# A change to a kernel

A Trainium2 kernel in Tile. Each change is traced through the code before it is run; then its result is given, and at the end why.

## The inputs

From the reference program:

~~~python
D_MODEL = 1024
BATCH = 1
SEQ = 2048
DEPTH = 1
N_ATTN_HEADS = 8
HEAD_DIM = 64
ATTN_WIDTH = N_ATTN_HEADS * HEAD_DIM
DILATED_PATTERNS = ((128, 1), (512, 4), (2048, 16))
SPAN = 128
MAX_DILATION = 16
PAD_MULT = MAX_DILATION * SPAN
LRU_WIDTH = D_MODEL // 2
N_LRU_BLOCKS = 8
LRU_BLOCK = LRU_WIDTH // N_LRU_BLOCKS
CONV_WIDTH = 4
LRU_C = 8.0
MIX_WIDTH = ATTN_WIDTH + LRU_WIDTH
IN_WIDTH = 3 * ATTN_WIDTH + 2 * LRU_WIDTH
D_FF = 4 * D_MODEL
NORM_EPS = 1e-6
kernel_name = "hybrid_dilated_attn_rglru_block"
_drawn_inputs = setup_inputs
def setup_inputs(seed: int = 0) -> dict:
    key = jax.random.key(seed)
    ks = jax.random.split(key, 20)
    f32 = jnp.float32
    def gain(k):
        return 1.0 + 0.05 * jax.random.normal(k, (DEPTH, D_MODEL), f32)
    u = jax.random.uniform(ks[10], (DEPTH, LRU_WIDTH), f32, 0.9, 0.999)
    a0 = u ** (1.0 / LRU_C)
    lru_lambda = jnp.log(a0) - jnp.log1p(-a0)
    return {
        "x": jax.random.normal(ks[0], (BATCH, SEQ, D_MODEL), f32),
        "mix_norm_pre": gain(ks[1]),
        "mix_norm_post": gain(ks[2]),
        "mlp_norm_pre": gain(ks[3]),
        "mlp_norm_post": gain(ks[4]),
        "w_in": jax.random.normal(ks[5], (DEPTH, D_MODEL, IN_WIDTH), f32) * D_MODEL ** -0.5,
        "conv_w": jax.random.normal(ks[6], (DEPTH, CONV_WIDTH, LRU_WIDTH), f32) * CONV_WIDTH ** -0.5,
        "conv_b": 0.01 * jax.random.normal(ks[7], (DEPTH, LRU_WIDTH), f32),
        "w_rgate": jax.random.normal(ks[8], (DEPTH, N_LRU_BLOCKS, LRU_BLOCK, LRU_BLOCK), f32) * LRU_BLOCK ** -0.5,
        "b_rgate": 0.01 * jax.random.normal(ks[9], (DEPTH, LRU_WIDTH), f32),
        "w_igate": jax.random.normal(ks[11], (DEPTH, N_LRU_BLOCKS, LRU_BLOCK, LRU_BLOCK), f32) * LRU_BLOCK ** -0.5,
        "b_igate": 0.01 * jax.random.normal(ks[12], (DEPTH, LRU_WIDTH), f32),
        "lru_lambda": lru_lambda,
        "w_out": jax.random.normal(ks[13], (DEPTH, MIX_WIDTH, D_MODEL), f32) * MIX_WIDTH ** -0.5,
        "w_ff_in": jax.random.normal(ks[14], (DEPTH, D_MODEL, D_FF), f32) * D_MODEL ** -0.5,
        "w_ff_out": jax.random.normal(ks[15], (DEPTH, D_FF, D_MODEL), f32) * D_FF ** -0.5,
    }
def setup_inputs(seed=0):
    import zlib
    import numpy as np
    out = dict(_drawn_inputs(seed))
    spreads = {}
    factors = {'b_rgate': 30.511, 'b_igate': 23.993}
    for name, (base, spread) in spreads.items():
        noise = np.random.default_rng([zlib.crc32(name.encode()), seed]).standard_normal(out[name].shape)
        drawn = base * np.exp(spread * noise) if base else spread * noise
        out[name] = __import__('jax').numpy.asarray(drawn.astype(out[name].dtype))
    for name, factor in factors.items():
        out[name] = (out[name] * factor).astype(out[name].dtype)
    return out
~~~

## The kernel

This version passes the check below. Parts that the changes do not touch are left out, as marked.

~~~python
import collections
import contextlib
import numpy as np
import concourse.bass as bass
import concourse.tile as tile
from concourse import mybir
F32 = mybir.dt.float32
F32R = mybir.dt.float32r
AF = mybir.ActivationFunctionType
ALU = mybir.AluOpType
PSUM = bass.MemoryType.PSUM
DRAM = bass.MemoryType.DRAM
P = 128
S = 2048
D = 1024
KT = D // P
TB = 512
NTB = S // TB
HD = 64
# ... lines 20 to 22 left out
HT = 1024
FT = DFF // P
FC = 2
NC = 4
MR = P // NC
NBH = HT // TB
NQH = HT // P
SQ2PI = 0.7978845608028654
EPS = 1e-6
NEG = -1.0e30
def f32(ap):
    return ap.bitcast(F32)
# ... lines 35 to 38 left out
def split(nc, hi, lo, src, lo_eng=None):
    return (nc.scalar.copy(out=hi, in_=src),
            (lo_eng or nc.vector).tensor_tensor(out=lo, in0=src, in1=f32(hi), op=ALU.subtract))
def rsqrt_mean(nc, pool, ss, k, name, eps, e=None):
# ... lines 43 to 56 left out
    if e is None:
        v.scalar_tensor_tensor(out=r, in0=t, scalar=1.5, in1=r0, op0=ALU.add, op1=ALU.mult)
    else:
        v.tensor_scalar(out=t, in0=t, scalar1=1.5, scalar2=None, op0=ALU.add)
        v.tensor_tensor(out=r, in0=t, in1=r0, op=ALU.mult)
    return r
def sumsq(nc, p, acc, src, name):
    junk = p.tile([P, src.shape[-1]], mybir.dt.bfloat16, tag="junk", bufs=1, name=f"junk_{name}")
    nc.scalar.activation(out=junk, in_=src, func=AF.Square, accum_out=acc)
class Project:
    def __init__(self, tc, p, pa, pl, bank, cst, scr, x, xT, g1, w_in):
        self.tc, self.nc, self.p, self.pa, self.bank, self.cst, self.scr = tc, tc.nc, p, pa, bank, cst, scr
        self.x, self.xT, self.w_in, self.pl, self.norm = x, xT, w_in, pl, {}
        self.h, self.bc, self.lo, self.due = [None] * NBH, [None] * NBH, tc.nc.gpsimd, []
        self.g1 = p.tile([P, KT], F32, tag="g1", name="g1_sb")
        self.g1_d = g1
    def load_w(self, hf, ct, lo_eng=None, px=None):
        nc, p = self.nc, px or self.p
        hi = p.tile([P, KT, P], F32R, tag="wH", bufs=4 if px else 2, name=f"wH{hf}_{ct}")
        lo = p.tile([P, KT, P], F32R, tag="wL", bufs=4 if px else 2, name=f"wL{hf}_{ct}")
        for half in range(2):
# ... lines 78 to 84 stand in the diff
        hi = p.tile([P, KT, P], F32R, tag="wH", bufs=4, name=f"wH0_{ct}")
        lo = p.tile([P, KT, P], F32R, tag="wL", bufs=4, name=f"wL0_{ct}")
        raws = [p.tile([P, KT // 2, P], F32, tag="wraw", bufs=6, name=f"wraw0_{ct}_{i}") for i in range(2)]
        jobs = list(START)
        def weights(k):
            while jobs and jobs[0][0] <= k:
                _, k0, k1 = jobs.pop(0)
                raw = raws[k0 // (KT // 2)][:, k0 % (KT // 2):k0 % (KT // 2) + k1 - k0, :]
                nc.sync.dma_start(out=raw, in_=self.w_in[ct, :, k0:k1, :])
                split(nc, hi[:, k0:k1, :], lo[:, k0:k1, :], raw)
        self.load_x(0, px, weights)
        return hi, lo
    def load_norm(self, tb, px=None):
# ... lines 98 to 101 left out
        ss = p.tile([P, 2, n], F32, tag="ss", bufs=2, name=f"ss{tb}")
        for j in range(n):
            for i in range(parts):
                if px:
                    t = px.tile([P, D], F32, tag="xn", bufs=4, name=f"xn{tb}_{j}")
                else:
                    t = self.pa.tile([P, TB], F32, tag="t512", bufs=3, name=f"xn{tb}_{j}_{i}")
                nc.sync.dma_start(out=t, in_=self.x[tb * TB + j * P:tb * TB + (j + 1) * P, i * w:(i + 1) * w])
                nc.scalar.activation(out=t, in_=t, func=AF.Square, accum_out=ss[:, i, j:j + 1])
        if parts == 2:
            nc.vector.tensor_tensor(out=ss[:, 0, :], in0=ss[:, 0, :], in1=ss[:, 1, :], op=ALU.add)
        self.norm[tb] = rsqrt_mean(nc, p, ss[:, 0, :], n, f"x{tb}", self.cst["eps"], nc.gpsimd if px else None)
# ... lines 114 to 122 stand in the diff
                raw = p.tile([P, TB], F32, tag=f"hL1_{k + SH - KT}", bufs=1, name=f"xr{tb}_{k}")
# ... lines 124 to 142 stand in the diff
        def made(j):
            dg.append((px or self.pa).tile([P, P], F32, tag="dg", bufs=2 if px else 1, name=f"dg{tb}_{j}"))
            nc.vector.tensor_scalar(out=dg[j], in0=self.cst["ident"], scalar1=r[:, j:j + 1], scalar2=None, op0=ALU.mult)
        def spread(j):
            if j == 0:
                pbc.append(self.bank("X", f"pbc{tb}"))
            nc.tensor.matmul(pbc[0][:, j * P:(j + 1) * P], self.cst["ones"], dg[j], start=True, stop=True)
            if j == TB // P - 1:
                nc.scalar.copy(out=bcast, in_=pbc[0])
        for j in range(TB // P):
            if px:
                made(j)
                spread(j)
            else:
                self.after(4 + 3 * j, lambda j=j: made(j))
                self.after(6 + 3 * j, lambda j=j: spread(j))
        self.bc[tb % NBH] = bcast
    def product(self, hf, ct, w, b, tag="P"):
        hi, lo = w
        pe = self.nc.tensor
        z = self.bank(tag, f"z{hf}_{ct}_{b}")
        for k in range(KT):
            hh, hl = self.h[b][k]
            pe.matmul(z, hi[:, k, :], hh, start=(k == 0), stop=False)
            pe.matmul(z, hi[:, k, :], hl, start=False, stop=False)
            pe.matmul(z, lo[:, k, :], hh, start=False, stop=(k == KT - 1))
            yield z
    def stored(self, kind, hf, pr, b, z):
        nc, p, scr = self.nc, self.p, self.scr
        v, pe = nc.vector, nc.tensor
        n = f"{hf}_{kind}{pr}_{b}"
        cs = slice(b * TB, (b + 1) * TB)
        zn = self.pa.tile([P, TB], F32, tag="t512", bufs=3, name=f"zn{n}")
        if kind == "q":
            v.scalar_tensor_tensor(out=zn, in0=z, scalar=HD ** -0.5, in1=self.bc[b], op0=ALU.mult, op1=ALU.mult)
        else:
            v.tensor_tensor(out=zn, in0=z, in1=self.bc[b], op=ALU.mult)
# ... lines 180 to 190 stand in the diff
            for j in range(TB // P):
# ... lines 192 to 203 stand in the diff
        now = [d for d in self.due if d[0] <= 0]
        self.due = [d for d in self.due if d[0] > 0]
        for _, fn in now:
            fn()
    def stream(self, jobs, between):
        first = {"q": 0, "k": 4, "v": 8, "x": 12, "g": 16}
        jobs = [(int(t[0]), [(t[i], int(t[i + 1])) for i in range(1, len(t), 2)]) for t in jobs.split()]
        tiles = [(hf, kind, i) for hf, ts in jobs for kind, i in ts]
        loaded = {}
        def load():
            if tiles:
                hf, kind, i = tiles.pop(0)
                loaded[hf, kind, i] = self.load_w(hf, first[kind] + i)
        load()
        for hf, ts in jobs:
            for b in range(NBH):
                for kind, i in ts:
                    if b == 0:
                        load()
                    between(hf, kind, i, b)
                    for n, last in enumerate(self.product(hf, first[kind] + i, loaded[hf, kind, i], b)):
                        self.passed()
                        if n < KT - 1:
                            yield
                    if kind in "qkv":
                        self.stored(kind, hf, i, b, last)
                    elif kind == "x":
                        self.convolved(hf, i, b, last, 10)
                    else:
                        self.gated(hf, i, b, last)
                    yield
        while self.due:
            self.passed()
    def recurrent_consts(self, conv_w, conv_b, w_r, b_r, w_i, b_i, lam):
        nc, p = self.nc, self.pl
        v, s, g = nc.vector, nc.scalar, nc.gpsimd
        self.cw = p.tile([P, 4, 4], F32, tag="cw", name="cw")
        nc.gpsimd.dma_start(out=self.cw, in_=conv_w)
        vec = self.vec = {}
        for nm, a in (("cb", conv_b), ("br", b_r), ("bi", b_i), ("lam", lam)):
            vec[nm] = p.tile([P, 4], F32, tag=f"vec_{nm}", name=f"vec_{nm}")
# ... lines 245 to 252 left out
        nl, ab, e, q, q2, hs = [sp[:, i] for i in range(6)]
# ... lines 254 to 266 left out
        self.ncs = p.tile([P, 4], F32, tag="ncs", name="ncs")
        self.pcs = p.tile([P, 4], F32, tag="pcs", name="pcs")
# ... lines 269 to 272 left out
        self.xc, self.open = {}, {}
        self.tail = p.tile([P, 4, 3], F32, tag="tail", name="tail")
        v.memset(self.tail, 0.0)
        self.state = p.tile([P, 4], F32, tag="state", name="state")
        v.memset(self.state, 0.0)
    def begin(self, w, px):
# ... lines 279 to 282 left out
        def followed(c, b, wait):
            self.convolved(0, c, b, z["x", c, b], wait, px)
# ... lines 285 to 295 left out
        self.after(5, first)
        product("x", 0, 1, "P")
        product("g", 0, 1, "P")
        self.after(3, second)
# ... lines 300 to 303 left out
    def convolved(self, hf, c, b, zx, wait, px=None):
        nc, p = self.nc, px if px and c % 2 else self.pl
        v, s = nc.vector, nc.scalar
        n = f"{hf}_{c}_{b}"
# ... lines 308 to 321 stand in the diff
        v, s, pe = nc.vector, nc.scalar, nc.tensor
# ... lines 323 to 353 stand in the diff
        n = f"{hf}_{c}_{b}"
# ... lines 355 to 372 stand in the diff
    nc = tc.nc
    v, s, g, pe = nc.vector, nc.scalar, nc.gpsimd, nc.tensor
    ident = cst["ident"]
    NK = (hf + 1) * HT
    NX = 2 * (hf + 1)
# ... lines 378 to 383 left out
    def transpose_split(blocks, dst_h, dst_l, name):
# ... lines 385 to 387 left out
        split(nc, dst_h, dst_l, t[:, 0:len(blocks) * P])
# ... lines 389 to 395 left out
        tags, bufs, n = (("thA", "tlA"), 1, n) if part == "A" else (("thB", "tlB"), 2, n)
        return [p.tile([P, (8 if hf else n) * P], F32R, tag=t, bufs=bufs, name=f"{t}{hf}") for t in tags]
    def fold(dst, o, pat, **kw):
        t = p.tile([HD, TB], F32, tag="fold", bufs=1, name="fold")
        s.copy(out=t, in_=o[HD:P, :])
        v.tensor_tensor(out=dst, in0=o[0:HD, :].rearrange(pat, **kw), in1=t.rearrange(pat, **kw), op=ALU.add)
    def softmax_rows(st, u, cols, sp, sm, parts, mask, name):
        neg = p.tile([P, len(parts)], F32, tag="neg", bufs=4, name=f"neg{name}")
        for j, (c0, w) in enumerate(parts):
            v.tensor_tensor_reduce(out=sm[:, c0:c0 + w], in0=sp[:, c0:c0 + w], in1=mask[:, mask.shape[-1] - w:],
                                   scale=1.0, scalar=-3.0e38, op0=ALU.add, op1=ALU.max,
# ... lines 407 to 412 left out
        def exps(parts=list(parts)):
            for j, (c0, w) in enumerate(parts):
                s.activation(out=sm[:, c0:c0 + w], in_=sm[:, c0:c0 + w], func=AF.Exp, bias=neg[:, j:j + 1],
                             accum_out=st[:, 1, u, cols[j]:cols[j] + 1])
# ... lines 417 to 423 stand in the diff
        else:
            kh, kl = [p.tile([P, NK], F32R, tag=f"k{x}", bufs=2, name=f"k{x}{n_}") for x in "hl"]
        vb = p.tile([P, NX * NC, P], F32R, tag="vb", bufs=1 + hf, name=f"vb{n_}")
        qa = (pw or p).tile([P, HT], F32R, tag="w" if hf else "qa", bufs=WB if hf else 1, name=f"qa{n_}")
        yield qs, kh, kl, vb, qa
        nc.sync.dma_start(out=f32(qs), in_=f32(scr["q"][hf][pr][u].rearrange("a c t -> c a t")))
        def by_runs():
            for i in range(NBH):
                v.tensor_copy(out=qa[:, i * TB:(i + 1) * TB].rearrange("p (n c m) -> p n c m", c=NC, m=MR), in_=runs(qs)[:, i])
        yield
        for a, t in ((0, kh), (1, kl)):
# ... lines 435 to 446 stand in the diff
        na = pj.tile([P, HT], F32, tag="na", bufs=2, name=f"na{n_}")
        nb = pj.tile([P, HT], F32, tag="nb", bufs=1 + hf, name=f"nb{n_}")
        return st, na, nb
    def values_a(pr):
        n_ = f"{hf}_{pr}"
        va = p.tile([P, NQH + hf, 2 * P], F32R, tag="va", bufs=1, name=f"va{n_}")
        if hf:
            nc.sync.dma_start(out=f32(va[:, 0, :]), in_=f32(scr["v"][0][pr][TB:HT, :].rearrange("(c n m) d -> c m n d", c=NC, m=MR)[:, :, 3]))
        for c in range(NC):
            cs = slice(c * MR, (c + 1) * MR)
            for i in range(NBH):
                t0 = i * TB + c * P
                (g if hf else nc.sync).dma_start(out=f32(va[cs, hf + 4 * i:hf + 4 * i + 4, :]),
                                                 in_=f32(scr["v"][hf][pr][t0:t0 + P, :].rearrange("(n m) d -> m n d", m=MR)))
        return va
    def units(pr):
# ... lines 463 to 466 left out
        def head(u):
            def get(rest=True):
                pair_env()
                if u not in env:
                    env["l", u] = head_loads(pr, u)
                    env[u] = next(env["l", u])
                for _ in env["l", u]:
                    if not rest:
                        break
                else:
                    if "va" not in env:
                        env["va"] = values_a(pr)
                return env[u]
            return get
        def part_a(u, b):
# ... lines 482 to 485 left out
            def scores(b2):
# ... lines 487 to 492 left out
                for j in range(2):
# ... lines 494 to 499 left out
                    dst = sp[:, c0:c0 + w].rearrange("p (n c m) -> p n c m", c=NC, m=MR)
# ... lines 501 to 510 left out
            def turn(b2):
                if "p" not in loc:
                    loc["p"] = probs("A", 8)
                th, tl = loc["p"]
                sm, s0 = loc[b2]
                ts = slice(4 * b2 * P + s0, 4 * (b2 + 1) * P)
                transpose_split([sm[:, i:i + P] for i in range(s0, TB, P)], th[:, ts], tl[:, ts], f"{n_}_{b}_{b2}")
            def values():
                th, tl = loc["p"]
# ... lines 520 to 523 left out
                for i, (kb, c0, c1) in enumerate(keys):
                    j = c0 // (2 * P)
                    dst = o[:, j * P:j * P + c1 - c0]
                    for x in (th, tl):
# ... lines 528 to 533 stand in the diff
            n_ = f"{hf}_{2 * pr + u}"
            row = slice(u * HD, (u + 1) * HD)
            get, loc = head(u), {}
            slots = [(x, i) for x in range(NX) for i in range(2) if x <= 2 * hf + i]
# ... lines 538 to 542 left out
            def scores(i):
                qs, kh, kl, vb, qa = get()
# ... lines 545 to 555 left out
                dst = sp[:, c0:c0 + w].rearrange("p (x m) -> p x m", m=P)
# ... lines 557 to 660 left out
GB = 6
SB = 4
BANKS = {"P": 2, "X": 1, "B": 2, "T": 2, "O": 1}
RINGS = {"A": "PPX", "C": "TTO"}
class Shared:
# ... lines 666 to 668 left out
        return self.px.tile(list(shape), F32, tag="r", bufs=RB, name=name)
    def w(self, name, shape=(P, D)):
        return self.px.tile(list(shape), F32, tag="w", bufs=WB, name=name)
    def pair(self, name, shape):
        return [self.pg.tile(list(shape), F32R, tag=f"f{x}", bufs=GB, name=f"{name}{x}") for x in "HL"]
    def s(self, name, shape, dt=F32):
# ... lines 675 to 681 stand in the diff
        wo[k] = [p.tile([P, D], F32R, tag=f"wo{x}{k}", name=f"wo{x}{hf}_{k}") for x in "HL"]
    for k in order:
        hi, lo = wo[k]
        between()
        with tc.issue_after(cst["load"].ins) if hf else contextlib.nullcontext():
# ... lines 687 to 693 stand in the diff
        self.nc, self.st = nc, p.tile([P, 7], F32, tag="nm", bufs=bufs, name=f"nm_{name}")
        self.first, self.second = self.st[:, 0:1], self.st[:, 1:2]
    def half(self):
        e, st = self.nc.vector, self.st
        e.tensor_scalar(out=st[:, 2:3], in0=self.first, scalar1=1.0 / D, scalar2=EPS, op0=ALU.mult, op1=ALU.add)
        e.tensor_scalar(out=st[:, 3:4], in0=st[:, 2:3], scalar1=-0.5, scalar2=None, op0=ALU.mult)
    def full(self):
        v, st = self.nc.vector, self.st
        ss, c, h, r = self.second, st[:, 4:5], st[:, 5:6], st[:, 6:7]
        self.root = self.nc.scalar.activation(out=c, in_=ss, func=AF.Sqrt, scale=1.0 / D, bias=st[:, 2:3])
        v.tensor_scalar(out=h, in0=ss, scalar1=-0.5 / D, scalar2=st[:, 3:4], op0=ALU.mult, op1=ALU.add)
        v.reciprocal(out=c, in_=c)
        v.scalar_tensor_tensor(out=h, in0=c, scalar=h, in1=c, op0=ALU.mult, op1=ALU.mult)
        v.scalar_tensor_tensor(out=r, in0=h, scalar=1.5, in1=c, op0=ALU.add, op1=ALU.mult)
        return r
def mix_columns(nc, sh, scr, hf, order, t):
    mx = {}
    for g0 in range(0, KT, 4):
        n = f"{hf}_{t}_{g0}"
        hi, lo = sh.pair(f"m{n}", (P, 4, P))
        k0 = order[g0]
# ... lines 715 to 721 left out
        self.nc, self.sh, self.p, self.scr, self.hf, self.wo, self.order, self.x = tc.nc, sh, p, scr, hf, wo, order, x
        self.ahead = self.load(0)
        self.gb = []
        for n, src in (("2", g2), ("3", g3)):
# ... lines 726 to 729 left out
        pe, order = self.nc.tensor, self.order
        o = self.sh.bank("AC"[i], f"m{self.hf}_{t}_{i}")
        ds = slice(i * TB, (i + 1) * TB)
# ... lines 733 to 738 left out
    def load(self, t):
        tt = self.hf * NQH + t
        xt = self.sh.w(f"xt{tt}")
        self.nc.sync.dma_start(out=xt, in_=self.x[tt * P:(tt + 1) * P, :])
        return xt
# ... lines 744 to 748 left out
        half = [slice(i * TB, (i + 1) * TB) for i in range(2)]
# ... lines 750 to 752 left out
        x2 = sh.w(f"x2_{tt}")
# ... lines 754 to 758 left out
        for i, ds in enumerate(half):
# ... lines 760 to 767 left out
        for i, ds in enumerate(half):
# ... lines 769 to 786 left out
        self.nc, self.sh, self.hf, self.H = nc, sh, hf, {}
# ... lines 788 to 793 left out
    def split(self, b, src, cs, e=None):
        return split(self.nc, self.H[b][0][:, :, cs], self.H[b][1][:, :, cs], src[:, :, cs], lo_eng=e)
# ... lines 796 to 798 left out
        th, c = divmod(t, TB // P)
        cs = slice(c * P, (c + 1) * P)
# ... lines 801 to 818 left out
    def sums(self, e, cs):
        (b11, t3), (b21, _) = self.R
        e.tensor_tensor(out=b11[:, :, cs], in0=t3[:, :, cs], in1=b11[:, :, cs], op=ALU.add)
        e.tensor_tensor(out=b21[:, :, cs], in0=b21[:, :, cs], in1=b11[:, :, cs], op=ALU.subtract)
    def late(self, b):
        (t2, _), (t4, b22) = self.R
# ... lines 825 to 841 left out
        raw = []
        f = {}
        def load(f):
            if hf and j < 2:
                return None, None
            t = place[j] if f == 0 and j < 2 else sh.w(f"w1r{n}_{f}", (P, KT, P))
            nc.sync.dma_start(out=t, in_=w1[2 * j + f])
            return t[:, 0:KH], t[:, KH:KT]
# ... lines 850 to 899 left out
        s.copy(out=z11, in_=a)
# ... lines 901 to 904 left out
        s.copy(out=z12, in_=a)
# ... lines 906 to 908 left out
        s.copy(out=z22, in_=a)
# ... lines 910 to 953 left out
    order = ORDER2[hf]
    m_at = {m: i for i, m in enumerate(order)}
    left, right = slice(0, TB), slice(TB, D)
    def factors(m, j):
        parts = load(m, j)
        for hi, lo in parts:
            split_there(nc, hi, lo)
        return [*parts[0], *parts[1]]
    def load(m, j):
        n = f"{hf}_{m}_{j}"
        at = j if hf else (m_at[m] * NJ + j) % 4
        parts = []
        for x, src in (("a", scr["a"][hf][j][:, SCR[m]]),
                       ("b", scr["w2"][j][:, plain[m]] if m in plain else scr["b"][j][:, SCR_B[m]])):
            if at < GB // 2:
                hi, lo = sh.pair(f"{x}{n}", (P, TB))
            elif at < (GB + SB // 2) // 2:
                hi, lo = [sh.s(f"{x}{n}{y}", (P, TB), F32R) for y in "HL"]
            else:
                hi, lo = [p.tile([P, TB], F32R, tag="e", bufs=4 * NJ - 2 * GB - SB, name=f"{x}{n}{y}") for y in "HL"]
            with tc.issue_after(cst["load"].ins) if "load" in cst else contextlib.nullcontext():
                cst["load"] = nc.sync.dma_start(out=f32(lo), in_=src)
            parts.append((hi, lo))
        return parts
# ... lines 978 to 984 left out
        lo, hi = y[t], y[n4 + t]
        dst = {1: lo[:, left], 2: lo[:, left], 6: hi[:, left], 4: hi[:, left], 7: hi[:, right], 5: hi[:, right],
               3: lo[:, right]}[m]
# ... lines 988 to 992 left out
        g4b.append(p.tile([P, D], F32, tag="g4b", name=f"g4b{hf}"))
# ... lines 994 to 996 left out
        x2 = sh.w(f"x2e{tt}")
# ... lines 998 to 1020 left out
        for ds in (left, right):
# ... lines 1022 to 1027 left out
        x2 = load_x2(tt)
# ... lines 1029 to 1037 left out
        for ds in (left, right):
            v.scalar_tensor_tensor(out=y[t][:, ds], in0=y[t][:, ds], scalar=r, in1=x2[:, ds], op0=ALU.mult, op1=ALU.add)
            nc.sync.dma_start(out=out[tt // NC, tt % NC][:, ds], in_=y[t][:, ds])
    g4b, banks = [], {}
    if hf == 0:
        sets = [(m, j) for m in order for j in range(NJ)]
        made, jobs = {}, []
# ... lines 1045 to 1121 left out
def interleave(units, rest, begin, gaps, pause=0):
    ends = []
# ... lines 1124 to 1133 left out
    for pr in range(NP):
        parts, ending, load = units(pr)
# ... lines 1136 to 1139 left out
    for _ in range(8):
# ... lines 1141 to 1145 left out
    for k, (_, turn, values, ending) in enumerate(todo):
# ... lines 1147 to 1183 left out
NJ = FT // 2
KH = KT // 2
ORDER2 = (1, 6, 5, 3, 2, 7, 4), (1, 2, 6, 7, 5, 4, 3)
START = ((0, 0, 2), (1, 2, 4), (3, 4, 8))
def trunk(tc, x, xT, g1, g2, g3, g4, w_in, conv_w, conv_b, w_r, b_r, w_i, b_i, lam, w_out, w1, w2,
# ... lines 1189 to 1191 left out
    def sb(name, side):
        return tc.tile_pool(name=name, bufs=1, side=side, reuse_waits="tile")
    def pp(name, side):
        return tc.tile_pool(name=name, bufs=1, side=side, space=PSUM, reuse_waits="tile")
    order = [4, 5, 6, 7, 0, 1, 2, 3]
    with (
        tc.tile_pool(name="cst", bufs=1, side="left") as c,
        tc.tile_pool(name="scr", bufs=1, space=DRAM) as d,
    ):
        cst = {}
        cst["ident"] = c.tile([P, P], F32, name="ident")
        nc.gpsimd.dma_start(out=cst["ident"], in_=ident_d)
        cst["sel"] = c.tile([P, NC + MR], F32, name="sel")
        nc.gpsimd.dma_start(out=cst["sel"], in_=sel_d)
        cst["ones"] = c.tile([P, P], F32, name="ones")
        nc.vector.memset(cst["ones"], 1.0)
        cst["eps"] = c.tile([P, 1], F32, name="eps")
# ... lines 1209 to 1213 left out
        scr = {
# ... lines 1215 to 1218 left out
            "mix": [d.tile([KT, P, HT], F32, name=f"smix{hf}") for hf in range(2)],
            "x2": [d.tile([P, D], F32, name=f"sx2{i}") for i in range(S // P)],
            "a": [[d.tile([P, 7, TB], F32, name=f"sa{hf}_{j}") for j in range(NJ)] for hf in range(2)],
            "b": [d.tile([P, 4, TB], F32, name=f"sb{j}") for j in range(NJ)],
            "w2": [d.tile([P, 3, TB], F32, name=f"sw2{j}") for j in range(NJ)],
            "f": {(j, m): d.tile([2, P, TB], F32, name=f"sf{j}_{m}") for j in AHEAD for m in AHEAD[j]},
            "wout": [d.tile([P, D], F32, name=f"swo{k}") for k in range(KT)],
        }
        per = contextlib.ExitStack()
        banks = per.enter_context(pp("banks", "left"))
        turn = collections.Counter()
        def bank(tag, name):
            if tag in RINGS:
                turn[tag] += 1
# ... lines 1233 to 1240 stand in the diff
            lst = contextlib.ExitStack()
            pl = lst.enter_context(sb("lru", "left"))
            pj = Project(tc, p1, p1a, pl, bank, cst, scr, x, xT, g1, w_in)
            pj.recurrent_consts(conv_w, conv_b, w_r, b_r, w_i, b_i, lam)
            xst = contextlib.ExitStack()
            px = xst.enter_context(sb("x0", "right"))
            w = {12: pj.load_start(12, px)}
            w[16] = pj.load_w(0, 16, nc.vector, px)
            w[13] = pj.load_w(0, 13, nc.vector, px)
            pj.load_norm(0, px)
            w[17] = pj.load_w(0, 17, nc.gpsimd, px)
            pj.load_x(1, px)
            pj.load_norm(1, px)
            with tc.manual_schedule(engines={mybir.EngineType.PE}):
                pj.begin(w, px)
            pj.load_norm(2, px)
            pj.load_norm(3, px)
            copies = [(scr["wout"][k], w_out[k]) for k in order]
            for j in range(NJ):
                copies += [(scr["w2"][j][:, 0], w2[2 * j][:, 0:TB]),
                           (scr["w2"][j][:, 1:3], w2[2 * j + 1].rearrange("p (a d) -> p a d", a=2))]
            def between(hf, kind, i, b):
                if (hf, kind, i, b) in NEWX:
# ... lines 1264 to 1291 stand in the diff
        sh.px = per.enter_context(sb("px", "left"))
        def half(hf, wo, mx):
            with contextlib.ExitStack() as st:
                F = Factors(nc, sh, hf, st.enter_context(sb(f"hA{hf}", "left")))
                h2 = {}
                po = st.enter_context(sb(f"op{hf}", "left"))
                with contextlib.nullcontext():
                    place = [po.tile([P, 4, TB], F32, name="place1")] if hf else [
                        po.tile([P, KT, P], F32, name=f"place0_{j}") for j in range(2)]
                    op = OutProj(tc, sh, po, scr, hf, wo, order, x, g2, g3)
                    def columns(t):
                        F.columns(cst["ident"], t, h2.pop(t))
                    for t in range(NQH):
# ... lines 1305 to 1313 left out
                    F.tiles(st.enter_context(sb(f"hB{hf}", "right")), F.LATE)
# ... lines 1315 to 1322 left out
                    made = F.done
                    for step in (1, "T2", 0, "T4", 1, "T1", 0, 1, "B22"):
                        with tc.issue_after(made[0].ins), tc.issue_after(made[1].ins):
                            if step in F.LATE:
                                made = F.late(step)
                            else:
                                next(pairs[step])
                                made = made if hf else sh.made
                end = mlp_in_rest(pairs)
                next(end)
            return end
        def run_all(steps):
            for _ in steps:
                pass
        with per, tc.manual_schedule(engines={mybir.EngineType.PE}):
            end = half(0, wo, ready)
            with sb("y0", "left") as p:
                rest = mlp_out(tc, sh, p, cst, scr, 0, w2, g4, out)
# ... lines 1341 to 1347 stand in the diff
                run_all(rest)
                with tc.issue_after(cst["load"].ins):
                    ready = [mix_columns(nc, sh, scr, 1, order, t) for t in range(2)]
            end = half(1, wo, ready)
            with sb("y1", "left") as p:
                rest = mlp_out(tc, sh, p, cst, scr, 1, w2, g4, out)
                next(rest)
# ... lines 1355 to 1365 stand in the diff
    run = np.arange(P).reshape(MR, NC).T.reshape(-1)
    dist = run[:, None] + P - np.concatenate([run, run + P])[None, :]
    mask_a = np.where((dist >= 0) & (dist <= P), 0.0, NEG).astype(np.float32)
    dist = np.arange(P)[:, None] + 3 * P - np.arange(4 * P)[None, :]
    mult = ((dist >= 0) & (dist <= P)) * 1 + ((dist >= 0) & (dist % 4 == 0))
# ... lines 1371 to 1373 left out
    return np.eye(P, dtype=np.float32), sel, mask_a, mask_b
def _layout(inp):
    a = {k: np.asarray(t) for k, t in inp.items()}
    col = lambda t, n: t.reshape(n, P).T
    blk = lambda t: t.reshape(4, 2, HD, HD).transpose(1, 2, 0, 3)
# ... lines 1379 to 1396 left out
    arrays, args = {}, []
# ... lines 1398 to 1406 left out
~~~

## The check

Each version is built for the chip and then run in the instruction-level simulator with its race detector on. The run must end, and the outputs must be finite and agree with the reference within bounds. A version can fail by a data race, a semaphore race, a deadlock, NaN or inf, wrong values, a read of memory that it has not written, or a refusal by the build. The simulator fills memory that was never written with NaN and refuses most reads of bytes that still belong to an earlier tile. Tile gives a tile its slot at its first write; tiles of one tag take their slots in the order in which the code first writes them, while other ready work may be reordered; a deadlock over slots is found when the kernel is built. The race detector takes semaphore waits and drains, with what follows from them, as order. Queue order serves between TensorE's matmuls and transposes, except in the row-tile case below; on another engine it does not order a compute instruction's write after an earlier compute instruction's read, whatever the distance. It also counts as data races, when nothing orders them, two engines on one PSUM bank and 32-partition quadrant, reads included; two matmuls from different row tiles of one tiling mode into one bank and quadrant; and two Pool instructions in which different Q7 cores both read or both write the same 16 partitions, the cores being counted from each operand's start partition. A wait on an engine's compute instruction covers its earlier compute instructions. Most reads of SBUF or PSUM bytes last written under another tensor's name are refused, padding included.

## Change 1, to the kernel above

~~~diff
--- before.py
+++ after.py
@@ -78,7 +78,11 @@
             k0 = half * (KT // 2)
             raw = (px or self.pa).tile([P, KT // 2, P], F32, tag="wraw", bufs=6 if px else 2, name=f"wraw{hf}_{ct}_{half}")
             nc.sync.dma_start(out=raw, in_=self.w_in[ct, :, k0:k0 + KT // 2, :])
-            split(nc, hi[:, k0:k0 + KT // 2, :], lo[:, k0:k0 + KT // 2, :], raw, lo_eng=lo_eng or self.lo)
+            args = hi[:, k0:k0 + KT // 2, :], lo[:, k0:k0 + KT // 2, :], raw, lo_eng or self.lo
+            if px:
+                split(nc, *args)
+            else:
+                self.split_later(8 + 2 * half, *args)
         return hi, lo
     def load_start(self, ct, px):
         nc, p = self.nc, px
@@ -114,9 +118,10 @@
     def load_x(self, tb, px=None, also=None):
         nc, p = self.nc, self.p
         cs = slice(tb * TB, (tb + 1) * TB)
-        row = []
+        row = self.h[tb % NBH] = []
         b = tb % NBH
-        for k in range(KT):
+        raws = {}
+        def load(k):
             if k < KT - SH:
                 raw = p.tile([P, TB], F32, tag=f"hL{b}_{k + SH}", bufs=1, name=f"xr{tb}_{k}")
             elif px and not b:
@@ -124,19 +129,30 @@
             elif px:
                 raw = px.tile([P, TB], F32, tag="xl", bufs=2, name=f"xr{tb}_{k}")
             else:
-                raw = self.pa.tile([P, TB], F32, tag="wraw", bufs=2, name=f"xr{tb}_{k}")
+                raw = self.pa.tile([P, TB], F32, tag="t512", bufs=3, name=f"xr{tb}_{k}")
             nc.sync.dma_start(out=raw, in_=self.xT[k, :, cs])
-            if tb == 0 and k == 0:
-                nc.sync.dma_start(out=self.g1, in_=self.g1_d)
+            raws[k] = raw
+        def upper(k):
             hi = p.tile([P, TB], F32R, tag="hH", bufs=2 * KT, name=f"hH{tb}_{k}")
             lo = p.tile([P, TB], F32R, tag=f"hL{b}_{k}", bufs=1, name=f"hL{tb}_{k}")
-            nc.scalar.activation(out=hi, in_=raw, func=AF.Identity, scale=self.g1[:, k:k + 1])
-            nc.vector.scalar_tensor_tensor(out=lo, in0=raw, scalar=self.g1[:, k:k + 1], in1=f32(hi),
+            nc.scalar.activation(out=hi, in_=raws[k], func=AF.Identity, scale=self.g1[:, k:k + 1])
+            row.append((hi, lo))
+        def lower(k):
+            hi, lo = row[k]
+            nc.vector.scalar_tensor_tensor(out=lo, in0=raws[k], scalar=self.g1[:, k:k + 1], in1=f32(hi),
                                            op0=ALU.mult, op1=ALU.subtract)
-            row.append((hi, lo))
-            if also:
-                also(k)
-        self.h[tb % NBH] = row
+        for k in range(KT):
+            if px:
+                load(k)
+                if tb == 0 and k == 0:
+                    nc.sync.dma_start(out=self.g1, in_=self.g1_d)
+                upper(k)
+                lower(k)
+                if also:
+                    also(k)
+            else:
+                for n, fn in ((k // 2, load), (5 + k, upper), (6 + k, lower)):
+                    self.after(n, lambda k=k, fn=fn: fn(k))
     def spread_norm(self, tb, px=None):
         nc, r, dg, pbc = self.nc, self.norm[tb], [], []
         bcast = self.p.tile([P, TB], F32, tag="bc", bufs=2, name=f"bc{tb}")
@@ -180,11 +196,13 @@
         if kind != "v":
             zh = self.pa.tile([P, TB], F32R, tag="zh", bufs=1, name=f"zh{n}")
             zl = self.pa.tile([P, TB], F32R, tag="zl", bufs=1, name=f"zl{n}")
-            self.cst["pool"] = split(nc, zh, zl, zn, lo_eng=self.lo)[1]
             dst = scr[kind][hf][pr]
-            for u in range(2):
-                nc.sync.dma_start(out=f32(dst[u, 0, :, cs]), in_=f32(zh[u * HD:(u + 1) * HD, :]))
-                nc.sync.dma_start(out=f32(dst[u, 1, :, cs]), in_=f32(zl[u * HD:(u + 1) * HD, :]))
+            def store(a, t):
+                for u in range(2):
+                    nc.sync.dma_start(out=f32(dst[u, a, :, cs]), in_=f32(t[u * HD:(u + 1) * HD, :]))
+            self.split_later(1, zh, zl, zn, self.lo)
+            self.after(2, lambda: store(0, zh))
+            self.after(4, lambda: store(1, zl))
             return
         def turned():
             pt = self.bank("X", f"vt{n}")
@@ -192,12 +210,15 @@
                 pe.transpose(pt[:, j * P:(j + 1) * P], zn[:, j * P:(j + 1) * P], self.cst["ident"])
             ptv = pt.rearrange("p (n h c) -> p n h c", h=2, c=HD)
             vs = self.pa.tile([P, TB // P, 2, 2, HD], F32R, tag="vst", bufs=1, name=f"vs{n}")
-            split(nc, vs[:, :, :, 0, :], vs[:, :, :, 1, :], ptv)
-            nc.sync.dma_start(out=f32(scr["v"][hf][pr][cs, :].rearrange("(n p) c -> p n c", p=P)),
-                              in_=f32(vs.rearrange("p n u a c -> p n (u a c)")))
+            self.split_later(1, vs[:, :, :, 0, :], vs[:, :, :, 1, :], ptv)
+            self.after(4, lambda: nc.sync.dma_start(out=f32(scr["v"][hf][pr][cs, :].rearrange("(n p) c -> p n c", p=P)),
+                                                    in_=f32(vs.rearrange("p n u a c -> p n (u a c)"))))
         self.after(4, turned)
     def after(self, n, fn):
         self.due.append([n, fn])
+    def split_later(self, n, hi, lo, src, lo_eng=None):
+        self.after(n, lambda: self.nc.scalar.copy(out=hi, in_=src))
+        self.after(n + 1, lambda: (lo_eng or self.nc.vector).tensor_tensor(out=lo, in0=src, in1=f32(hi), op=ALU.subtract))
     def passed(self):
         for d in self.due:
             d[0] -= 1
@@ -308,14 +329,22 @@
         xr = p.tile([P, TB + 3], F32, tag="xr", bufs=1, name=f"xr{n}")
         s.copy(out=xr[:, 0:3], in_=self.tail[:, c, :])
         v.tensor_tensor(out=in_time(xr[:, 3:TB + 3]), in0=by_residue(zx), in1=by_residue(self.bc[b]), op=ALU.mult)
-        s.copy(out=self.tail[:, c, :], in_=xr[:, TB:TB + 3])
         xc = p.tile([P, TB], F32, tag="xc", bufs=2 if p is self.pl else 1, name=f"xc{n}")
-        s.activation(out=xc, in_=xr[:, 3:TB + 3], func=AF.Identity, scale=self.cw[:, c, 3:4],
-                     bias=self.vec["cb"][:, c:c + 1])
-        for t in (2, 1, 0):
-            v.scalar_tensor_tensor(out=xc, in0=xr[:, t:t + TB], scalar=self.cw[:, c, t:t + 1], in1=xc,
-                                   op0=ALU.mult, op1=ALU.add)
         self.xc[c, b], self.open[hf, c, b] = xc, None
+        def taps():
+            s.copy(out=self.tail[:, c, :], in_=xr[:, TB:TB + 3])
+            s.activation(out=xc, in_=xr[:, 3:TB + 3], func=AF.Identity, scale=self.cw[:, c, 3:4],
+                         bias=self.vec["cb"][:, c:c + 1])
+        def sums():
+            for t in (2, 1, 0):
+                v.scalar_tensor_tensor(out=xc, in0=xr[:, t:t + TB], scalar=self.cw[:, c, t:t + 1], in1=xc,
+                                       op0=ALU.mult, op1=ALU.add)
+        if px:
+            taps()
+            sums()
+        else:
+            self.after(1, taps)
+            self.after(3, sums)
         self.after(wait, lambda: self.opened(hf, c, b, p, px))
     def opened(self, hf, c, b, p, px):
         nc, vec, xc = self.nc, self.vec, self.xc[c, b]
@@ -323,31 +352,36 @@
         n = f"{hf}_{c}_{b}"
         pr = self.bank("X", f"pr{n}")
         pe.matmul(pr, self.bd["r"][:, c, :], xc, start=True, stop=True)
-        r = p.tile([P, TB], F32, tag="lr", bufs=1, name=f"r{n}")
-        s.activation(out=r, in_=pr, func=AF.Tanh, scale=0.5, bias=vec["br"][:, c:c + 1])
-        def rest():
+        r, i, th, a2 = [p.tile([P, TB], F32, tag=t, bufs=1, name=f"{t}{n}") for t in ("lr", "li", "lt", "la")]
+        def gate_r():
+            s.activation(out=r, in_=pr, func=AF.Tanh, scale=0.5, bias=vec["br"][:, c:c + 1])
+        def gate_i():
             pi = self.bank("O" if px else "X", f"pi{n}")
             pe.matmul(pi, self.bd["i"][:, c, :], xc, start=True, stop=True)
-            i = p.tile([P, TB], F32, tag="li", bufs=1, name=f"i{n}")
-            s.activation(out=i, in_=pi, func=AF.Tanh, scale=0.5, bias=vec["bi"][:, c:c + 1])
-            th = p.tile([P, TB], F32, tag="lt", bufs=1, name=f"th{n}")
-            s.activation(out=th, in_=r, func=AF.Tanh, scale=self.pcs[:, c:c + 1], bias=self.pcs[:, c:c + 1])
-            s.activation(out=r, in_=r, func=AF.Exp, scale=self.ncs[:, c:c + 1], bias=self.ncs[:, c:c + 1])
-            a2 = p.tile([P, TB], F32, tag="la", bufs=1, name=f"a2{n}")
-            s.activation(out=a2, in_=r, func=AF.Square)
+            acts = [
+                lambda: s.activation(out=i, in_=pi, func=AF.Tanh, scale=0.5, bias=vec["bi"][:, c:c + 1]),
+                lambda: s.activation(out=th, in_=r, func=AF.Tanh, scale=self.pcs[:, c:c + 1], bias=self.pcs[:, c:c + 1]),
+                lambda: s.activation(out=r, in_=r, func=AF.Exp, scale=self.ncs[:, c:c + 1], bias=self.ncs[:, c:c + 1]),
+                lambda: s.activation(out=a2, in_=r, func=AF.Square)]
+            for fn in acts[1:] + acts[:1] if not px else acts:
+                fn()
+        def weight():
             v.scalar_tensor_tensor(out=th, in0=a2, scalar=1.0, in1=th, op0=ALU.add, op1=ALU.mult)
+            v.scalar_tensor_tensor(out=i, in0=i, scalar=1.0, in1=xc, op0=ALU.add, op1=ALU.mult)
+        def root():
             s.activation(out=th, in_=th, func=AF.Sqrt, scale=0.25)
-            v.scalar_tensor_tensor(out=i, in0=i, scalar=1.0, in1=xc, op0=ALU.add, op1=ALU.mult)
+        def state():
             v.tensor_tensor(out=i, in0=i, in1=th, op=ALU.mult)
             v.tensor_tensor_scan(out=xc, data0=r, data1=i, initial=self.state[:, c:c + 1], op0=ALU.mult, op1=ALU.add)
             v.tensor_copy(out=self.state[:, c:c + 1], in_=xc[:, TB - 1:TB])
             ends = self.open.pop((hf, c, b))
             if ends:
                 ends()
-        if px:
-            rest()
-        else:
-            self.after(4, rest)
+        for wait, fn in ((0, gate_r), (2, gate_i), (4, weight), (5, root), (7, state)):
+            if px:
+                fn()
+            else:
+                self.after(wait, fn)
     def gated(self, hf, c, b, zg, px=None):
         nc, p, xc = self.nc, px if px and c % 2 else self.pl, self.xc[c, b]
         v, s = nc.vector, nc.scalar
@@ -355,18 +389,24 @@
         gr = p.tile([P, TB], F32, tag="gr", bufs=1, name=f"gr{n}")
         v.tensor_tensor(out=gr, in0=zg, in1=self.bc[b], op=ALU.mult)
         ge = p.tile([P, TB], F32, tag="ge", bufs=1, name=f"ge{n}")
-        s.activation(out=ge, in_=gr, func=AF.Square)
-        v.scalar_tensor_tensor(out=ge, in0=ge, scalar=1.0 / 0.044715, in1=gr, op0=ALU.add, op1=ALU.mult)
-        s.activation(out=ge, in_=ge, func=AF.Tanh, scale=SQ2PI * 0.044715)
-        v.scalar_tensor_tensor(out=ge, in0=ge, scalar=1.0, in1=gr, op0=ALU.add, op1=ALU.mult)
+        steps = [
+            lambda: s.activation(out=ge, in_=gr, func=AF.Square),
+            lambda: v.scalar_tensor_tensor(out=ge, in0=ge, scalar=1.0 / 0.044715, in1=gr, op0=ALU.add, op1=ALU.mult),
+            lambda: s.activation(out=ge, in_=ge, func=AF.Tanh, scale=SQ2PI * 0.044715),
+            lambda: v.scalar_tensor_tensor(out=ge, in0=ge, scalar=1.0, in1=gr, op0=ALU.add, op1=ALU.mult)]
+        for wait, fn in zip((1, 2, 3, 5), steps):
+            if px:
+                fn()
+            else:
+                self.after(wait, fn)
         def ends():
             v.scalar_tensor_tensor(out=by_residue(ge), in0=by_residue(ge), scalar=0.5, in1=in_time(xc), op0=ALU.mult,
                                    op1=ALU.mult)
             nc.gpsimd.dma_start(out=scr_cols(self.scr["mix"][hf][4 + c], b), in_=ge)
-        if (hf, c, b) in self.open:
+        if (hf, c, b) in self.open and px:
             self.open[hf, c, b] = ends
         else:
-            self.after(5, ends)
+            self.after(6, ends)
 def scr_cols(t, b):
     return t[:, b * TB:(b + 1) * TB]
 def attention(tc, p, bank, cst, scr, hf, mask_a_d, mask_b_d, pj, pw=None, px=None):
@@ -417,7 +457,6 @@
         return exps
     def head_loads(pr, u):
         n_ = f"{hf}_{2 * pr + u}"
-        ud = slice(u * P, (u + 1) * P)
         qs = pw.tile([P, HT], F32R, tag="w", bufs=WB, name=f"qs{n_}") if hf else p.tile([P, HT], F32R, tag="qs", bufs=2, name=f"qs{n_}")
         if px:
             kh, kl = [px.tile([P, NK], F32R, tag="r", bufs=4, name=f"k{x}{n_}") for x in "hl"]
@@ -435,12 +474,15 @@
             for x in range(hf + 1):
                 nc.sync.dma_start(out=f32(t[:, x * HT:(x + 1) * HT]), in_=f32(twice(scr["k"][x][pr][u, a])))
                 yield
-        for x in range(hf + 1):
-            if x:
-                yield
-            nc.sync.dma_start(out=f32(vb[:, x * NQH:(x + 1) * NQH, :]),
-                              in_=f32(scr["v"][x][pr].rearrange("(g p) d -> p g d", p=P)[:, :, ud]))
+        for x in range(hf):
+            load_vb(pr, u, x, vb)
+            yield
+        if hf:
+            load_vb(pr, u, 1, vb)
         by_runs()
+    def load_vb(pr, u, x, vb):
+        nc.sync.dma_start(out=f32(vb[:, x * NQH:(x + 1) * NQH, :]),
+                          in_=f32(scr["v"][x][pr].rearrange("(g p) d -> p g d", p=P)[:, :, u * P:(u + 1) * P]))
     def pair_loads(pr):
         n_ = f"{hf}_{pr}"
         st = {k: pj.tile([P, 2, 2, NQH], F32, tag=f"st{k}", bufs=2, name=f"st{k}{n_}") for k in "AB"}
@@ -528,6 +570,8 @@
                         pe.matmul(dst, env["va"][:, kb + hf, ud], x[:, c0:c1], start=(i == 0 and x is th),
                                   stop=(i == len(keys) - 1 and x is tl))
                 fold(runs(env["na"])[row, b], o, "p (n c m) -> p n c m", c=NC, m=MR)
+                if hf == 0 and b == 0:
+                    load_vb(pr, u, 0, get()[3])
             return [lambda i=i: scores(i) for i in range(2)], [lambda i=i: turn(i) for i in range(2)], values
         held = {}
         def part_b(u, c):
@@ -675,7 +719,7 @@
         return self.pg.tile(list(shape), dt, tag="s", bufs=SB, name=name)
 def split_there(nc, hi, lo, lo_eng=None):
     split(nc, hi, lo, f32(lo), lo_eng)
-def load_w_out(tc, p, w_out, hf, order, cst, between):
+def load_w_out(tc, p, w_out, hf, order, cst, between, later=None):
     nc = tc.nc
     wo = {}
     for k in reversed(order):
@@ -687,7 +731,10 @@
             nc.sync.dma_start(out=f32(lo), in_=w_out[k])
         for i in range(2):
             ds = slice(i * TB, (i + 1) * TB)
-            split_there(nc, hi[:, ds], lo[:, ds])
+            if later:
+                later(8 + 3 * i, hi[:, ds], lo[:, ds], f32(lo[:, ds]))
+            else:
+                split_there(nc, hi[:, ds], lo[:, ds])
     return wo
 class Norm:
     def __init__(self, nc, p, name, bufs=4):
@@ -1233,8 +1280,8 @@
                 tag = RINGS[tag][turn[tag] % 3 - 1]
             return banks.tile([P, TB], F32, tag=tag, bufs=BANKS[tag], name=name)
         wst = contextlib.ExitStack()
-        def load_wo(hf, between=lambda: None):
-            return load_w_out(tc, wst.enter_context(sb(f"wo{hf}", "right")), scr["wout"], hf, order, cst, between)
+        def load_wo(hf, between, later=None):
+            return load_w_out(tc, wst.enter_context(sb(f"wo{hf}", "right")), scr["wout"], hf, order, cst, between, later)
         with contextlib.ExitStack() as st:
             p1a = st.enter_context(sb("p1a", "left"))
             p1 = st.enter_context(sb("p1", "left"))
@@ -1264,28 +1311,26 @@
                     n = NEWX[hf, kind, i, b]
                     pj.load_x(n)
                     pj.spread_norm(n)
-                if "pool" not in cst:
-                    return
-                with tc.issue_after(cst["pool"].ins):
-                    for dst, src in copies[:1 if len(copies) > 2 * NJ else 2]:
-                        nc.gpsimd.dma_start(out=dst, in_=src)
-                del copies[:1 if len(copies) > 2 * NJ else 2]
+                if copies and (hf or kind == "q" and i > 0 or "pool" in cst):
+                    cst["pool"] = True
+                    nc.gpsimd.dma_start(out=copies[0][0], in_=copies[0][1])
+                    del copies[0]
             place = {"S": ("B", "B"), "pT": ("T", "T"), "o": ("O", "T")}
-            with tc.manual_schedule(engines={mybir.EngineType.PE}):
+            with tc.manual_schedule(engines=ORDERED):
                 steps = pj.stream(JOBS, between)
-                for _ in range(8 * AHEADJOBS):
-                    next(steps)
+                def run(n):
+                    for _ in range(n):
+                        next(steps, None)
+                run(8 * AHEADJOBS)
                 xst.close()
                 with sb("at0", "right") as pa:
                     interleave(attention(tc, pa, lambda k, n: bank(place[k][0], n), cst, scr, 0, mask_a, mask_b, pa), steps,
                                16, (1, 1, 1, 3, 4, 3), 10)
-                for _ in range(REST):
-                    next(steps)
                 pg = per.enter_context(sb("g2", "right"))
                 sh = Shared(pg, bank)
                 lst.close()
-                wo = load_wo(0)
                 pj.lo = nc.vector
+                wo = load_wo(0, lambda: run(12), pj.split_later)
                 for _ in steps:
                     pass
             ready = [mix_columns(nc, sh, scr, 0, order, t) for t in range(2)]
@@ -1341,7 +1386,7 @@
                 next(rest)
                 run_all(end)
                 with sb("at1", "right") as pa:
-                    with tc.manual_schedule(engines={mybir.EngineType.Activation, mybir.EngineType.DVE, mybir.EngineType.SP}):
+                    with tc.manual_schedule(engines=ORDERED - {mybir.EngineType.PE}):
                         interleave(attention(tc, pa, lambda k, n: bank(place[k][1], n), cst, scr, 1, mask_a, mask_b, p,
                                              sh.px, sh.px), rest, FIRSTFILL, (2, 2, 2, 2, 1, 1))
                 wo = load_wo(1, lambda: [next(rest, None) for _ in range(4)])
@@ -1355,11 +1400,11 @@
                 run_all(end)
                 run_all(rest)
 SH = 2
-JOBS = ("0q0 0k0 0v0 0x2 0g2 0q1 0k1 0v1 0q2 0k2 0v2 0x3 0q3 0g3 0k3v3 1x0q0 1g0 1k0 1x1 1v0 1g1 1x2 1g2 1x3 1g3 "
+JOBS = ("0q0 0k0 0v0 0x2 0g2 0q1 0k1 0v1 0q2 0k2 0v2 0x3 0q3 0g3 0k3 0v3 1x0 1q0 1g0 1k0 1x1 1v0 1g1 1x2 1g2 1x3 1g3 "
         "1q1 1k1 1v1 1q2 1k2 1v2 1q3 1k3 1v3")
-NEWX = {(0, "k", 3, 1): 2, (1, "x", 0, 0): 3}
+NEWX = {(0, "v", 3, 1): 2, (1, "x", 0, 0): 3}
 AHEADJOBS = 10
-REST = 0
+ORDERED = {getattr(mybir.EngineType, e) for e in ("PE", "Activation", "DVE", "SP")}
 def _by_residue(t):
     return t.reshape(NTB, P, NC, -1).transpose(0, 2, 1, 3).reshape(t.shape)
 def _constants():
~~~

### Trace

Step 1. Hunks in diff order.
- `load_w`: without `px`, the split is deferred by 8 or 10 passes (`wraw`, `wH`, `wL`).
- `load_x`: `self.h[...]` is set at once. Load, upper and lower are deferred at k//2, 5+k and 6+k. Raws 6 and 7 move from `wraw` to `t512` (3 slots).
- `stored`: the split and stores of `zh`, `zl` and `vst` are deferred. `turned` stays at `after(4, ...)` on bank X.
- `split_later` is new.
- `convolved`, `opened`, `gated`: their steps are spread over passes.
- Attention: `load_vb` is issued from `values`.
- `load_w_out`: an optional `later`.
- `between`: one copy per call.
- `ORDERED` puts PE, Activation, DVE and SP in code order.
- `JOBS` splits `0k3v3` and `1x0q0`. `NEWX` moves tb 2 to `(0, "v", 3, 1)`.

Step 2. The pass clock. `stream` calls `self.passed()` after every yield of `product`, which yields KT = 8 times. Each (tile, b) therefore takes 8 passes, and `between` runs before the first. `passed` decrements and runs entries at or below 0, so `after(n)` for n ≥ 1 runs in the n-th pass from then. `after(0)` runs in the first.

Step 3. Does a product read a row before `upper` appends it? Set pass 0 at `between(0, "v", 3, 1)`. tb 2 replaces `self.h[0]`, while the product under way reads `self.h[1]`. `upper(k)` runs at pass 5+k and `lower(k)` at 6+k. The next job is `1x0` at b = 0, which reads row k after 8+k passes. Both halves of row k are emitted by 6+k, so the row exists in time. For tb 3 the same holds one job later, on `self.h[1]`. This closes on the delays in `for n, fn in ((k // 2, load), (5 + k, upper), (6 + k, lower))`.

Step 4. The hL slots. Raw k sits in `hL0_{k+2}` and lo k in `hL0_k`. Lo 2 is first written by `lower(2)` at pass 8. Its slot holds raw 0, last read by `lower(0)` at pass 6. The old lo tiles of tb 0 were last read by the product of v3 at b = 0, which was emitted before pass 0. No wait here points forward.

Step 5. `t512`. Raws 6 and 7 of tb 2 are loaded at pass 3. The zn of v3 at b = 0 is freed by its `turned` at pass 4, and the zn of v3 at b = 1 is written after pass 8. The two raws take the slots of k3's zn tiles, whose subtractions are already emitted, and the later zn takes the slot freed at pass 4. This much fits three slots.

Step 6. Bank X, with `BANKS` giving it one buffer. `spread_norm(2)` is called by `between` at pass 0. `self.after(6 + 3 * j, ...)` puts `spread(j)` at passes 6, 9, 12 and 15. `spread(0)` takes `self.bank("X", ...)`. The tile's only reader is `nc.scalar.copy(out=bcast, in_=pbc[0])`, issued when j = 3, in pass 15. X is thus held by pbc2 from its first matmul in pass 6 until that copy.

Which other X users fall in that window? The v3 tile at b = 0 was stored just before pass 0, so its `turned` runs at pass 4. Its copy is at pass 5 and its subtraction at pass 6. `spread(0)` on PE waits for that DVE subtraction, which depends only on earlier transposes and the copy. `made(0)`, ahead of it on DVE, does not need the spread. That wait resolves.

The v3 tile at b = 1 is stored after pass 8, so its `self.after(4, turned)` runs at pass 12. It calls `self.bank("X", f"vt{n}")` and writes `pt` with four transposes.

Step 7. Is the order at pass 12 a cycle? PE order is: spread(0) at 6, spread(1) at 9, spread(2) at 12, the transposes of `pt` at 12, spread(3) at 15. The transposes need the single X slot. That slot is released only after the ACT copy of pbc2, which reads columns written by spread(3). PE is in `ORDERED`, so spread(3) cannot pass the transposes. The transposes wait for the copy, the copy for spread(3), and spread(3) for the transposes. The cycle is closed.

Step 8. Could some route avoid it? X belongs to no ring when requested by that name: `RINGS` holds only A and C, and the tile is made with `bufs=BANKS[tag]`. `pbc` and `pt` are separate tiles of the same tag, first written in code order. Under the old `JOBS`, `0k3v3` ran k3 and v3 together within each b. The call came at k3, b = 1, and v3 at b = 1 was stored at pass 16, its `turned` landing at pass 20. The copy at 15 came before it. The move to `(0, "v", 3, 1)` removes those eight passes.

Step 9. A second instance. `load_x(3)` and `spread_norm(3)` come at `(1, "x", 0, 0)`, now pass 8. Their spread(0) falls at pass 14, before spread(3) of tb 2 at pass 15, on the same one-slot tag. Formerly that call came at pass 16. The same cycle would form even without the transposes.

Step 10. The remaining places. In `opened`, `pr` is read by `gate_r` in the next pass and `pi` is taken at the second. `pi` is read in the same call, so it does not hold X across a later PE write. In `gated`, `ends` at 6 follows the last step at 5, and `state` of the same tile belongs to an earlier job. `load_vb` at hf = 0 comes from `values` with b = 0. The readers of `vb` are in left-out lines, so nothing is claimed there. The number of steps the interleave consumes before `lst.close()` is likewise not printed.

Step 11. Weighing. The deferred instructions keep their engines and their operands' memories, as before, so no refusal by operand appears. The slot cycle on X does not depend on timing: PE order is fixed and the slot count is one. Slot cycles are found when the kernel is built, before any value or race is examined. The forecast is a deadlock at the `vt` transposes of v3, b = 1, against `pbc2`.

Verdict before the run: it deadlocks (chance of passing: 5 in 100).

### Result

The version deadlocked.

~~~text
DeadlockException: Deadlock detected!
Tile vt0_v3_1_3354 (needed by I-3355, InstMatmult from kernel.py::210) is waiting for a slot of tag 'X' of pool 'banks' (bufs=1); all of that tag's slots are held by pbc2_3250.
Tile xr3_7_3329 (needed by I-3330, InstDMACopy from kernel.py::133) is waiting for a slot of tag 't512' of pool 'p1a' (bufs=3); all of that tag's slots are held by xr2_7_3206, xr3_6_3327, zn0_v3_1_3280.
If the tiles on a line above must be live at the same time, raise bufs= for their tag or give some of them another tag.
  line 1448, in kernel: with tile.TileContext(nc, schedule_with_timeline_sim=True) as tc:
~~~

## Trying a fix

Step 7 found it: `vt0_v3_1` waits for `X` under `pbc2`. `t512` is overbooked too: `xr3_7` loads at pass 11, before `xr2_7` is freed at 13. Likewise `gate_i` of `1x1` meets `1v0`'s `turned`. Also `q0`'s split follows its product. Only delays need mending.

~~~diff
--- before.py
+++ after.py
@@ -80,5 +80,5 @@
             nc.sync.dma_start(out=raw, in_=self.w_in[ct, :, k0:k0 + KT // 2, :])
             args = hi[:, k0:k0 + KT // 2, :], lo[:, k0:k0 + KT // 2, :], raw, lo_eng or self.lo
-            if px:
+            if px or hf + ct == 0:
                 split(nc, *args)
             else:
@@ -152,5 +152,5 @@
                     also(k)
             else:
-                for n, fn in ((k // 2, load), (5 + k, upper), (6 + k, lower)):
+                for n, fn in ((k - 1, load), (5 + k, upper), (6 + k, lower)):
                     self.after(n, lambda k=k, fn=fn: fn(k))
     def spread_norm(self, tb, px=None):
@@ -171,6 +171,6 @@
                 spread(j)
             else:
-                self.after(4 + 3 * j, lambda j=j: made(j))
-                self.after(6 + 3 * j, lambda j=j: spread(j))
+                self.after(6 + j, lambda j=j: made(j))
+                self.after(7 + j, lambda j=j: spread(j))
         self.bc[tb % NBH] = bcast
     def product(self, hf, ct, w, b, tag="P"):
@@ -378,5 +378,5 @@
             if ends:
                 ends()
-        for wait, fn in ((0, gate_r), (2, gate_i), (4, weight), (5, root), (7, state)):
+        for wait, fn in ((0, gate_r), (1, gate_i), (4, weight), (5, root), (7, state)):
             if px:
                 fn()
~~~

The `pbc2` matmuls run at passes 7 to 10, between the `vt` tiles of 4 to 6 and 12 to 14; `pbc3` takes 15 to 18. Raws 6 and 7 of tb 3 load at 13 and 14, after their slots are free. `gate_i` ends before `turned`, and `q0` is split at once. No tile grows. The left-out interleave may still load scratch before a deferred store, or close the `lru` pool too early. Chance of passing: 62 in 100.

The patched version passed the check.

The run confirms the patched version, which was not run on a chip, as a whole; no run tested the `gate_i`, `t512` or `q0` edit alone. The patch cures the fault: in the passes counted here, the last reader of each `X` tile is emitted before the next tile's first write. It gives up some lead of the raw loads and `q0`'s deferred split. The forecast's risk about the interleave was a guess at left-out lines.

## Why change 1 failed

A tile keeps its slot until its last reader, so on an engine held in code order that reader must be emitted before the first write of the next tile that needs that slot, or rest on nothing behind it. Before the change, `0k3v3` turned v3 at b = 1 in pass 20, after the `bcast` copy; raws 6 and 7 used `wraw`; `rest` followed `turned`; and `load_w` split at once.

On a chip. The build stops while the instructions are being ordered, so no program exists and nothing reaches a chip.

The trace in hindsight. Steps 6 and 7 decided it: passes 6, 9, 12 and 15 against 12 recount correctly, and the message names the same pair. Step 5 stops at tb 2; it never counts tb 3's two raws in pass 11, which make five tiles for three `t512` slots. On the printed lines that shortage alone closes no cycle, since `turned` in pass 12 and `lower` in passes 12 and 13 free slots without needing a load behind it; whether the left-out attention work closes one is not shown. Step 9's second cycle (14 before 15) recounts correctly, but no run shows it alone; the patched version lacks it, since the `bcast` copy of `pbc2` is emitted in pass 10 and tb 3 spreads from 15.

On X, Step 10 asks only what `pr` and `pi` hold. It misses that, counted from the storing of `1x1` at b = 1, `turned` of `1v0` takes X in pass 12 just ahead of `gate_i`. Step 1 lists the deferred weight split, but no step asks whether the first tile, `q0`, is split before its product. Neither was tested alone. `vb`'s readers and the interleave's step count rest on left-out lines; the result does not settle them singly.

To carry over. When work is spread over deferred passes on an engine kept in code order, list the pass of every first write and last read for each tag with few slots, include the first job, and recount after any change to the job order or to the call that starts the work.
